# A change to a kernel

A Trainium2 kernel in Tile. Each change is traced through the code before it is run; then its result is given, and at the end why.

## The inputs

From the reference program:

~~~python
D_MODEL = 1024
BATCH = 1
SEQ = 1024
DEPTH = 1
CHUNK = 64
HEAD_DIM = 64
D_A = 384
HEADS_A = D_A // HEAD_DIM
D_B = 256
HEADS_B = D_B // HEAD_DIM
D_C = 384
HEADS_C = D_C // HEAD_DIM
D_MIX = D_A + D_B + D_C
IN_COLS = 2 * D_A + 3 * D_B + 2 * D_C
CONV_A_WIDTH = 31
CONV_B_WIDTH = 3
SG_BLOCK = 128
PEER_HEADS = 8
D_KEY = 256
N_KEYS = 128
N_EXPERTS = N_KEYS * N_KEYS
TOPK = 16
PEER_BLOCK = 128
PLE_DIM = 256
EPS = 1e-6
kernel_name = "hybrid_conv_sgmlp_peer_trunk"
_drawn_inputs = setup_inputs
def setup_inputs(seed: int = 0) -> dict:
    key = jax.random.key(seed)
    ks = jax.random.split(key, 24)
    L, D = DEPTH, D_MODEL
    nrm = lambda k, shp, sc: jax.random.normal(k, shp, jnp.float32) * sc
    gain = lambda k, shp: 1.0 + 0.05 * jax.random.normal(k, shp, jnp.float32)
    return {
        "x": nrm(ks[0], (BATCH, SEQ, D), 1.0),
        "p": nrm(ks[1], (DEPTH, BATCH, SEQ, PLE_DIM), 1.0),
        "g_mix": gain(ks[2], (L, D)),
        "w_in": nrm(ks[3], (L, D, IN_COLS), D ** -0.5),
        "conv_a_w": nrm(ks[4], (L, CONV_A_WIDTH, D_A), CONV_A_WIDTH ** -0.5),
        "conv_a_b": nrm(ks[5], (L, D_A), 0.02),
        "ln_a_g": gain(ks[6], (L, D_A)),
        "ln_a_b": nrm(ks[7], (L, D_A), 0.02),
        "conv_b_w": nrm(ks[8], (L, CONV_B_WIDTH, D_B), CONV_B_WIDTH ** -0.5),
        "ln_c_g": gain(ks[9], (L, D_C)),
        "ln_c_b": nrm(ks[10], (L, D_C), 0.02),
        "w_s": nrm(ks[11], (L, HEADS_C, SG_BLOCK, SG_BLOCK), 0.5 * SG_BLOCK ** -0.5),
        "b_s": gain(ks[12], (L, HEADS_C, SG_BLOCK)),
        "w_out": nrm(ks[13], (L, D_MIX, D), D_MIX ** -0.5),
        "g_ffn": gain(ks[14], (L, D)),
        "w_q": nrm(ks[15], (L, D, PEER_HEADS * D_KEY), D ** -0.5),
        "sub_keys": nrm(ks[16], (L, PEER_HEADS, 2, N_KEYS, D_KEY // 2), (D_KEY // 2) ** -0.5),
        "expert_u": nrm(ks[17], (L, N_EXPERTS, D), D ** -0.5),
        "expert_v": nrm(ks[18], (L, N_EXPERTS, D), 0.1),
        "g_ple": gain(ks[19], (L, D)),
        "w_pe": nrm(ks[20], (L, PLE_DIM, D), PLE_DIM ** -0.5),
        "w_pg": nrm(ks[21], (L, D, D), D ** -0.5),
        "g_final": gain(ks[22], (D,)),
    }
def setup_inputs(seed=0):
    import zlib
    import numpy as np
    out = dict(_drawn_inputs(seed))
    spreads = {}
    factors = {'conv_a_b': 4.803,
     'ln_a_g': 3.258,
     'ln_a_b': 8.0,
     'ln_c_g': 5.779,
     'ln_c_b': 23.134,
     'b_s': 2.678,
     'g_ffn': 6.657,
     'g_ple': 38.203}
    for name, (base, spread) in spreads.items():
        noise = np.random.default_rng([zlib.crc32(name.encode()), seed]).standard_normal(out[name].shape)
        drawn = base * np.exp(spread * noise) if base else spread * noise
        out[name] = __import__('jax').numpy.asarray(drawn.astype(out[name].dtype))
    for name, factor in factors.items():
        out[name] = (out[name] * factor).astype(out[name].dtype)
    return out
~~~

## The kernel

This version passes the check below.

~~~python
from contextlib import ExitStack
import concourse.bass as bass
import concourse.tile as tile
from concourse import mybir
from concourse._compat import with_exitstack
from concourse.masks import make_identity
F32 = mybir.dt.float32
F32R = mybir.dt.float32r
BF = mybir.dt.bfloat16
I32 = mybir.dt.int32
U32 = mybir.dt.uint32
AF = mybir.ActivationFunctionType
OP = mybir.AluOpType
AX = mybir.AxisListType
P = 128
D = 1024
S = 1024
EPS = 1e-6
NEG = -3.4028234663852886e38
NH = 8
K = 16
@with_exitstack
def trunk(ctx: ExitStack, tc: tile.TileContext, x, pT, w_inF, w_inV, chan, ln_c, w_sT, b_s, w_out, g_row,
          w_q, skT, expert_u, expert_uT, expert_v, w_pe, w_pg, out):
    nc = tc.nc
    const = ctx.enter_context(tc.tile_pool(name="const", bufs=1))
    small = ctx.enter_context(tc.tile_pool(name="small", bufs=4))
    pick = ctx.enter_context(tc.tile_pool(name="pick", bufs=4))
    dram = ctx.enter_context(tc.tile_pool(name="dram", bufs=1, space=bass.MemoryType.DRAM))
    def row_const(pool, name, src, i, n):
        t = pool.tile([P, n], F32, name=name, bufs=1)
        nc.sync.dma_start(t, bass.AP(tensor=src.tensor, offset=src.offset + i * n, ap=[[0, P], [1, n]]))
        return t
    ident = const.tile([P, P], F32, name="ident")
    make_identity(nc, ident)
    half = const.tile([P, 8], F32, name="half")
    nc.vector.memset(half, -0.5)
    eps = const.tile([P, 1], F32, name="eps")
    nc.vector.memset(eps, EPS)
    ch = const.tile([P, chan.shape[1]], F32, name="ch")
    nc.sync.dma_start(ch, chan)
    o = 93
    conv_a_b, ln_a_g, ln_a_b = ch[:, o:o + 3], ch[:, o + 3:o + 6], ch[:, o + 6:o + 9]
    conv_b_w = ch[:, o + 9:o + 15]
    g_mix, g_ple = ch[:, o + 15:o + 23], ch[:, o + 23:o + 31]
    g_ffn = row_const(const, "g_ffn", g_row, 0, D)
    rB = const.tile([P, 8], F32, name="rB")
    UAT, RATE = 6, 3
    FG, BG = 3, 7
    DENSE = (1, 2, 3, 4)
    EARLY = 0
    GATHER = (0, 5, 6, 7)
    UE, WR = 1, 8
    NA = len(DENSE)
    TABLE = DENSE
    NT = len(TABLE)
    h1d = [dram.tile([P, D], F32, name=f"h1d{t}") for t in range(8)]
    h2d = {t: dram.tile([P, D], F32, name=f"h2d{t}") for t in GATHER}
    nTd = dram.tile([P, 8, NA * P], F32, name="nTd")
    TG = 32
    Wd = {t: dram.tile([P, P // TG, P, TG], F32, name=f"Wd{t}") for t in TABLE}
    fctx = ExitStack()
    work = fctx.enter_context(tc.tile_pool(name="work", bufs=2))
    gath = fctx.enter_context(tc.tile_pool(name="gathF", bufs=FG))
    group = fctx.enter_context(tc.tile_pool(name="group", bufs=1))
    wstream = fctx.enter_context(tc.tile_pool(name="wstream", bufs=2))
    rowp = fctx.enter_context(tc.tile_pool(name="rowp", bufs=2))
    fconst = fctx.enter_context(tc.tile_pool(name="fconst", bufs=1))
    wbp = fctx.enter_context(tc.tile_pool(name="wbp", bufs=2))
    psum = fctx.enter_context(tc.tile_pool(name="psum", bufs=2, space=bass.MemoryType.PSUM))
    blk = fconst.tile([P, P], F32, name="blk")
    iota = fconst.tile([P, P], F32, name="iota")
    nc.gpsimd.iota(iota, pattern=[[1, P]], base=0, channel_multiplier=0, allow_small_or_imprecise_dtypes=True)
    iotaP = psum.tile([P, P], F32, name="iotaP", bufs=1)
    nc.vector.tensor_copy(iotaP, iota)
    nc.vector.memset(blk, 0.0)
    nc.vector.memset(blk[0:64, 0:64], 1.0 / 64)
    nc.vector.memset(blk[64:128, 64:128], 1.0 / 64)
    HB = 4
    iota16 = fconst.tile([P, K, HB * K], BF, name="iota16")
    nc.gpsimd.iota(iota16, pattern=[[1, K], [0, HB * K]], base=0, channel_multiplier=0,
                   allow_small_or_imprecise_dtypes=True)
    lnc = fconst.tile([P, 2, 384], F32, name="lnc")
    nc.sync.dma_start(lnc, bass.AP(tensor=ln_c.tensor, offset=ln_c.offset, ap=[[0, P], [384, 2], [1, 384]]))
    wsT = fconst.tile([P, 6, P], F32, name="wsT")
    nc.sync.dma_start(wsT, w_sT)
    nc.vector.memset(wsT[64:128, :, 0:64], 0.0)
    bs = fconst.tile([P, 3, P], F32, name="bs")
    for h in range(2):
        nc.sync.dma_start(bs[h * 64:h * 64 + 64],
                          bass.AP(tensor=b_s.tensor, offset=b_s.offset + h * P, ap=[[0, 64], [2 * P, 3], [1, P]]))
    halo_a = fconst.tile([P, 3, 30], F32, name="halo_a")
    nc.vector.memset(halo_a, 0.0)
    halo_b = fconst.tile([P, 2, 2], F32, name="halo_b")
    nc.vector.memset(halo_b, 0.0)
    def rms(h, junk, tag, r=None, eng=nc.vector):
        ss = small.tile([P, 2], F32, name="ss" + tag)
        nc.scalar.activation(junk, h, AF.Square, accum_out=ss[:, 0:1])
        eng.tensor_scalar(ss[:, 1:2], ss[:, 0:1], 1.0 / D, EPS, op0=OP.mult, op1=OP.add)
        if r is None:
            r = small.tile([P, 1], F32, name="r" + tag)
        nc.gpsimd.tensor_tensor(r, ss[:, 1:2], half[:, 0:1], op=OP.pow)
        return r
    def transpose_rows(dst, src, g=None, tag="mm"):
        for c0 in range(0, 8, 4):
            pt = psum.tile([P, 4, P], F32, name=tag)
            for c in range(4):
                nc.tensor.transpose(pt[:, c], src[:, (c0 + c) * P:(c0 + c + 1) * P], ident)
            if g is None:
                nc.scalar.copy(dst[:, c0:c0 + 4], pt)
            else:
                for c in range(4):
                    nc.scalar.activation(dst[:, c0 + c], pt[:, c], AF.Copy, scale=g[:, c0 + c:c0 + c + 1])
    picks, keys, weights = {}, {}, {}
    def mix_in(t0, nt):
        T = nt * P
        aT = group.tile([P, 8, T], F32, name="aT")
        for t in range(nt):
            a = rowp.tile([P, D], F32, name="a")
            nc.sync.dma_start(a, x[(t0 + t) * P:(t0 + t + 1) * P])
            r = rms(a, rowp.tile([P, D], BF, name="junk1", bufs=1), "1")
            nc.scalar.activation(a, a, AF.Copy, scale=r)
            transpose_rows(aT[:, :, t * P:(t + 1) * P], a, g_mix, tag="z")
        yT = group.tile([P, 8, T], F32, name="yT")
        def zchunks(*js):
            pz = psum.tile([P, 2, T], F32, name="z")
            for i, j in enumerate(js):
                w = wstream.tile([P, 8, P], F32, name="w1", bufs=2)
                nc.sync.dma_start(w, w_inF[j])
                for c in range(8):
                    nc.tensor.matmul(pz[:, i], w[:, c], aT[:, c], start=c == 0, stop=c == 7)
            return [pz[:, i] for i in range(len(js))]
        yas, accs = [], []
        for j in range(3):
            pg, pv = zchunks(3 + j, j)
            sg = work.tile([P, T], F32, name="sg")
            nc.scalar.activation(sg, pg, AF.Sigmoid)
            ya = work.tile([P, 30 + T], F32, name="ya", bufs=3)
            nc.scalar.copy(ya[:, 0:30], halo_a[:, j])
            nc.vector.tensor_mul(ya[:, 30:], pv, sg)
            nc.scalar.copy(halo_a[:, j], ya[:, T:T + 30])
            yas.append(ya)
        for j in range(3):
            acc = work.tile([P, T], F32, name="cacc", bufs=3)
            nc.scalar.activation(acc, yas[j][:, 0:T], AF.Identity, scale=ch[:, j * 31:j * 31 + 1],
                                 bias=conv_a_b[:, j:j + 1])
            accs.append(acc)
        for k in range(1, 31):
            for j in range(3):
                nc.vector.scalar_tensor_tensor(accs[j], yas[j][:, k:k + T], ch[:, j * 31 + k:j * 31 + k + 1],
                                               accs[j], op0=OP.mult, op1=OP.add)
        for j in range(2):
            pc, px = zchunks(8 + j, 10 + j)
            cg = work.tile([P, T], F32, name="sg")
            nc.scalar.copy(cg, pc)
            m = work.tile([P, 2 + T], F32, name="mb")
            nc.scalar.copy(m[:, 0:2], halo_b[:, j])
            nc.vector.tensor_mul(m[:, 2:], px, cg)
            nc.scalar.copy(halo_b[:, j], m[:, T:T + 2])
            acc = work.tile([P, T], F32, name="bacc")
            nc.scalar.activation(acc, m[:, 0:T], AF.Copy, scale=conv_b_w[:, j * 3:j * 3 + 1])
            for k in range(1, 3):
                nc.vector.scalar_tensor_tensor(acc, m[:, k:k + T], conv_b_w[:, j * 3 + k:j * 3 + k + 1], acc,
                                               op0=OP.mult, op1=OP.add)
            pb, = zchunks(6 + j)
            nc.vector.tensor_mul(yT[:, 3 + j], pb, acc)
        vn = group.tile([P, nt, 384], F32, name="vn")
        for s in range(3):
            wv = wstream.tile([P, 8, P], F32, name="w1", bufs=2)
            nc.sync.dma_start(wv, w_inV[s])
            for t in range(nt):
                pv = psum.tile([P, 2, 64], F32, name="z")
                for c in range(8):
                    nc.tensor.matmul(pv, aT[:, c, t * P:(t + 1) * P], wv[:, c], start=c == 0, stop=c == 7)
                nc.scalar.copy(vn[:, t, s * P:s * P + P], pv.rearrange("p h c -> p (h c)"))
        for t in range(nt):
            st = small.tile([P, 4, 6], F32, name="st")
            vc = vn[:, t].rearrange("p (h c) -> p h c", h=6)
            nc.vector.tensor_reduce(st[:, 0], vc, axis=AX.X, op=OP.add)
            nc.vector.tensor_scalar(st[:, 1], st[:, 0], 1.0 / 64, None, op0=OP.mult)
            nc.vector.tensor_sub(vc, vc, st[:, 1, :, None].to_broadcast([P, 6, 64]))
            sq = work.tile([P, 6, 64], F32, name="vsq", bufs=1)
            nc.scalar.activation(sq, vc, AF.Square)
            nc.vector.tensor_reduce(st[:, 2], sq, axis=AX.X, op=OP.add)
            nc.vector.tensor_scalar(st[:, 3], st[:, 2], 1.0 / 64, EPS, op0=OP.mult, op1=OP.add)
            rv = small.tile([P, 6], F32, name="rv")
            nc.gpsimd.tensor_tensor(rv, st[:, 3], half[:, 0:6], op=OP.pow)
            nc.vector.tensor_mul(vc, vc, rv[:, :, None].to_broadcast([P, 6, 64]))
            nc.vector.tensor_mul(vn[:, t], vn[:, t], lnc[:, 0])
            nc.vector.tensor_add(vn[:, t], vn[:, t], lnc[:, 1])
        for js in ((0, 1), (2,)):
            for j, pu in zip(js, zchunks(*[12 + j for j in js])):
                u = work.tile([P, nt, P], F32, name="sg")
                nc.scalar.copy(u.rearrange("p a b -> p (a b)"), pu)
                pm = psum.tile([P, nt, P], F32, name="z")
                for t in range(nt):
                    for h in range(2):
                        hh = 2 * j + h
                        nc.tensor.matmul(pm[h * 64:h * 64 + 64, t], vn[:, t, hh * 64:hh * 64 + 64], wsT[:, hh],
                                         start=True, stop=True)
                mx = work.tile([P, nt, P], F32, name="bacc")
                nc.vector.tensor_add(mx, pm, bs[:, j:j + 1].to_broadcast([P, nt, P]))
                nc.vector.tensor_mul(yT[:, 5 + j].rearrange("p (a b) -> p a b", a=nt), mx, u)
        for j in range(3):
            acc = accs[j]
            pm = psum.tile([P, 2, T], F32, name="z")
            nc.tensor.matmul(pm[:, 0], blk, acc, start=True, stop=True)
            xc = work.tile([P, T], F32, name="xc")
            nc.vector.tensor_sub(xc, acc, pm[:, 0])
            sq = work.tile([P, T], F32, name="csq")
            nc.scalar.activation(sq, xc, AF.Square)
            nc.tensor.matmul(pm[:, 1], blk, sq, start=True, stop=True)
            rs = work.tile([P, T], F32, name="csq")
            nc.scalar.activation(rs, pm[:, 1], AF.Sqrt, bias=eps)
            nc.vector.reciprocal(rs, rs)
            nc.vector.tensor_mul(xc, xc, rs)
            nc.scalar.activation(yT[:, j], xc, AF.Silu, bias=ln_a_b[:, j:j + 1], scale=ln_a_g[:, j:j + 1])
        return yT
    def mix_out(t0, nt, yT):
        T = nt * P
        nT = group.tile([P, 8, T], F32, name="nT")
        hs = rowp.tile([P, nt, D], F32, name="h", bufs=1)
        nc.sync.dma_start(hs, x[t0 * P:(t0 + nt) * P].rearrange("(t p) d -> p t d", p=P))
        for s in range(8):
            w = wstream.tile([P, 8, P], F32, name="wo", bufs=2)
            nc.sync.dma_start(w, w_out[s])
            po = psum.tile([P, nt, P], F32, name="mm")
            for t in range(nt):
                for c in range(8):
                    nc.tensor.matmul(po[:, t], yT[:, c, t * P:(t + 1) * P], w[:, c], start=c == 0, stop=c == 7)
            h = hs[:, :, s * P:s * P + P]
            nc.vector.tensor_add(h, po, h)
            fill()
        for t in range(nt):
            h = hs[:, t]
            nc.sync.dma_start(h1d[t0 + t], h)
            r = rms(h, rowp.tile([P, D], BF, name="junk2", bufs=1), "2", rB[:, t0 + t:t0 + t + 1])
            nc.vector.scalar_tensor_tensor(h, h, r, g_ffn, op0=OP.mult, op1=OP.mult)
            transpose_rows(nT[:, :, t * P:(t + 1) * P], h)
        own = [t for t in range(nt) if t0 + t in DENSE]
        if own:
            a0 = DENSE.index(t0 + own[0]) * P
            nc.sync.dma_start(nTd[:, :, a0:a0 + len(own) * P], nT[:, :, own[0] * P:(own[-1] + 1) * P])
        return nT
    def choose(t0, nt, nT):
        T = nt * P
        top = []
        for t in range(nt):
            tv = work.tile([P, 2, NH, K], F32, name="tv")
            ti = work.tile([P, 2, NH, K], U32, name="ti")
            top.append((tv, ti))
        for h in range(NH):
            pq = psum.tile([P, 2, T], F32, name="mm")
            sk = wstream.tile([P, 2, P], F32, name="sk", bufs=2)
            nc.sync.dma_start(sk, skT[:, 2 * h:2 * h + 2])
            for side in range(2):
                w = wstream.tile([P, 8, P], F32, name="w3", bufs=2)
                nc.sync.dma_start(w, w_q[2 * h + side])
                for c in range(8):
                    nc.tensor.matmul(pq[:, side], w[:, c], nT[:, c], start=c == 0, stop=c == 7)
            q = work.tile([P, 2, T], F32, name="q", bufs=1)
            nc.scalar.copy(q, pq)
            ps = psum.tile([P, nt, 2, P], F32, name="mm")
            s = work.tile([P, nt, 2, P], F32, name="s")
            for t in range(nt):
                for side in range(2):
                    nc.tensor.matmul(ps[:, t, side], q[:, side, t * P:(t + 1) * P], sk[:, side],
                                     start=True, stop=True)
            nc.scalar.copy(s, ps)
            for t in range(nt):
                tv, ti = top[t]
                for side in range(2):
                    top16(tv[:, side, h], ti[:, side, h], s[:, t, side])
            fill()
        for t in range(nt):
            picks[t0 + t] = select(t0 + t, *top[t])
    filler, n_gt = [], [0]
    def fill():
        for _ in range(RATE):
            while filler:
                if next(filler[0], None) is None:
                    filler.pop(0)
                    continue
                break
    def top16(v, i, s):
        nc.vector.max(v[:, 0:8], s)
        nc.vector.max_index(i[:, 0:8], v[:, 0:8], s)
        s2 = work.tile([P, s.shape[1]], F32, name="s2", bufs=4)
        nc.vector.match_replace(s2, v[:, 0:8], s, NEG)
        nc.vector.max(v[:, 8:16], s2)
        nc.vector.max_index(i[:, 8:16], v[:, 8:16], s2)
    def select(t, tv, ti):
        cand = work.tile([P, NH, 80], F32, name="cand", bufs=1)
        v1, v2 = tv[:, 0], tv[:, 1]
        nc.vector.tensor_add(cand[:, :, 0:16], v1[:, :, 0:1].to_broadcast([P, NH, 16]), v2)
        nc.vector.tensor_add(cand[:, :, 16:72].rearrange("p h (i j) -> p h i j", i=7),
                             v1[:, :, 1:8, None].to_broadcast([P, NH, 7, 8]),
                             v2[:, :, None, 0:8].to_broadcast([P, NH, 7, 8]))
        nc.vector.tensor_add(cand[:, :, 72:80], v1[:, :, 8:16], v2[:, :, 0:1].to_broadcast([P, NH, 8]))
        vals = work.tile([P, NH, K], F32, name="vals")
        pos = work.tile([P, NH, K], U32, name="pos")
        for h in range(NH):
            top16(vals[:, h], pos[:, h], cand[:, h])
        f = work.tile([P, 5, NH * K], BF, name="pf")
        p_ = pos.rearrange("p h k -> p (h k)")
        sh = work.tile([P, NH * K], U32, name="sh")
        nc.vector.tensor_scalar(sh, p_, 3, None, op0=OP.logical_shift_right)
        nc.vector.tensor_copy(f[:, 0], p_)
        nc.vector.tensor_scalar(f[:, 1], sh, -1.0, 0.0, op0=OP.add, op1=OP.max)
        nc.vector.scalar_tensor_tensor(f[:, 1], f[:, 0], -64.0, f[:, 1], op0=OP.add, op1=OP.max)
        ib = work.tile([P, 2, NH * K], BF, name="ib")
        nc.vector.tensor_copy(ib[:, 0], f[:, 1])
        nc.vector.tensor_scalar(f[:, 2], f[:, 1], 8.0, 8.0, op0=OP.mult, op1=OP.add)
        nc.vector.scalar_tensor_tensor(f[:, 2], f[:, 1], 64.0, f[:, 2], op0=OP.add, op1=OP.min)
        nc.vector.tensor_scalar(f[:, 3], f[:, 1], 0.0, 8.0, op0=OP.is_equal, op1=OP.mult)
        nc.vector.tensor_sub(f[:, 4], f[:, 0], f[:, 2])
        nc.vector.tensor_add(ib[:, 1], f[:, 4], f[:, 3])
        own = work if t in GATHER else wbp
        e = own.tile([P, 2, NH * K], F32, name="e", bufs=2 if t in GATHER else 5)
        for side in range(2):
            for h0 in range(0, NH, HB):
                c = slice(h0 * K, (h0 + HB) * K)
                tb = work.tile([P, K, HB, K], BF, name="tb", bufs=1)
                nc.scalar.copy(tb, ti[:, side, h0:h0 + HB].rearrange("p h i -> p i h")[:, :, :, None]
                               .to_broadcast([P, K, HB, K]))
                oh = work.tile([P, K, HB * K], BF, name="oh", bufs=2)
                nc.vector.tensor_tensor(oh, iota16, ib[:, side, None, c].to_broadcast([P, K, HB * K]), op=OP.is_equal)
                nc.vector.tensor_tensor(oh, oh, tb.rearrange("p i h k -> p i (h k)"), op=OP.mult)
                for w in (8, 4, 2):
                    nc.vector.tensor_add(oh[:, 0:w], oh[:, 0:w], oh[:, w:2 * w])
                nc.vector.tensor_add(e[:, side, c], oh[:, 0], oh[:, 1])
        own = wbp if t in DENSE else pick
        gate = own.tile([P, NH, K], F32, name="gate", bufs=4)
        nc.vector.tensor_sub(gate, vals, vals[:, :, 0:1].to_broadcast([P, NH, K]))
        nc.scalar.activation(gate, gate, AF.Exp)
        gs = small.tile([P, 2, NH], F32, name="gs")
        nc.vector.tensor_reduce(gs[:, 0], gate, axis=AX.X, op=OP.add)
        nc.vector.reciprocal(gs[:, 1], gs[:, 0])
        nc.vector.tensor_mul(gate, gate, gs[:, 1, :, None].to_broadcast([P, NH, K]))
        gate = gate.rearrange("p h k -> p (h k)")
        keys[t] = e
        if t in DENSE:
            return None, gate
        idx = pick.tile([P, NH * K], I32, name="idx")
        nc.vector.scalar_tensor_tensor(idx, e[:, 0], 128.0, e[:, 1], op0=OP.mult, op1=OP.add)
        return idx, gate
    def gate_table(t):
        e, gate = keys[t], picks[t][1]
        gT = wbp.tile([P, P], F32, name="gT", bufs=1)
        eT = wbp.tile([P, 2, P], F32, name="eT", bufs=1)
        pe = psum.tile([P, 4, P], F32, name="gt", bufs=3)
        nc.tensor.transpose(pe[:, 0], gate, ident)
        for side in range(2):
            nc.tensor.transpose(pe[:, 1 + side], e[:, side], ident)
        nc.scalar.copy(gT, pe[:, 0])
        mT = wbp.tile([P, P], F32, name="mT", bufs=1)
        nc.scalar.activation(mT, pe[:, 0], AF.Copy, scale=-1.0)
        nc.scalar.copy(eT, pe[:, 1:3])
        for g in range(P // TG):
            st = wbp.tile([P, P, TG], F32, name="st")
            for q in range(0, TG, 4):
                c = g * TG + q
                n_gt[0] += 1
                oh1 = wbp.tile([P, 4, P], F32, name="oh1", bufs=2)
                nc.vector.tensor_tensor(oh1, iotaP[:, None, :].to_broadcast([P, 4, P]),
                                        eT[:, 0, c:c + 4, None].to_broadcast([P, 4, P]), op=OP.is_equal)
                oh2 = wbp.tile([P, 4, P], F32, name="oh2", bufs=2)
                for k in range(4):
                    k2, gk = eT[:, 1, c + k:c + k + 1], gT[:, c + k:c + k + 1]
                    if n_gt[0] % 2:
                        nc.gpsimd.tensor_scalar(oh2[:, k], iota, k2, gk, op0=OP.is_equal, op1=OP.mult)
                    else:
                        nc.scalar.activation(oh2[:, k], iota, AF.Square, scale=-1.0, bias=k2)
                        nc.scalar.activation(oh2[:, k], oh2[:, k], AF.Relu, bias=gk, scale=mT[:, c + k:c + k + 1])
                pw = psum.tile([P, P, 4], F32, name="gt", bufs=3)
                for k in range(4):
                    nc.tensor.matmul(pw[:, :, k], oh2[:, k], oh1[:, k], start=True, stop=True)
                nc.scalar.copy(st[:, :, q:q + 4], pw)
                if q % 8:
                    yield True
            nc.sync.dma_start(Wd[t][:, g], st)
    def dense():
        T = NA * P
        NG = 4
        nT = []
        nh = dhold.tile([P, 8, T], F32R, name="nh", bufs=1)
        nl = dhold.tile([P, 8, T], F32R, name="nl", bufs=1)
        for c in range(8):
            raw = da.tile([P, T], F32, name="ah" if c % 2 else "al")
            nc.sync.dma_start(raw, nTd[:, c])
            nc.scalar.copy(nh[:, c], raw)
            nc.vector.tensor_sub(nl[:, c], raw, nh[:, c].bitcast(F32))
        vraw, a_s, ws = {}, {}, {}
        def u_stage(b):
            if b % NG == 0:
                w = dw.tile([P, T // TG, NG, TG], F32, name="w")
                for i, t in enumerate(DENSE):
                    nc.sync.dma_start(w[:, i * (P // TG):(i + 1) * (P // TG)], Wd[t][:, :, b:b + NG])
                ws[b // NG] = w
            u = du.tile([P, 8, P], F32, name="u")
            nc.sync.dma_start(u, expert_uT[b])
            uh = du.tile([P, 8, P], F32R, name="uh")
            nc.scalar.copy(uh, u)
            ul = du.tile([P, 8, P], F32R, name="ul")
            nc.gpsimd.tensor_tensor(ul, u, uh.bitcast(F32), op=OP.subtract)
            v = dv.tile([P, D], F32, name="v")
            nc.sync.dma_start(v, expert_v[b * P:(b + 1) * P])
            for s in range(2):
                vh = dv.tile([P, 512], F32R, name="vh", bufs=NG * 2 + 1)
                nc.scalar.copy(vh, v[:, s * 512:s * 512 + 512])
                vl = dv.tile([P, 512], F32R, name="vl", bufs=NG * 2 + 1)
                nc.gpsimd.tensor_tensor(vl, v[:, s * 512:s * 512 + 512], vh.bitcast(F32), op=OP.subtract)
                vraw[b, s] = vh, vl
            ph = psum.tile([P, T], F32, name="z")
            for c in range(8):
                nc.tensor.matmul(ph, uh[:, c], nh[:, c], start=c == 0, stop=False)
                nc.tensor.matmul(ph, uh[:, c], nl[:, c], start=False, stop=False)
                nc.tensor.matmul(ph, ul[:, c], nh[:, c], start=False, stop=c == 7)
            nc.scalar.activation(ph, ph, AF.Gelu_apprx_tanh)
            wv = ws[b // NG][:, :, b % NG]
            nc.vector.tensor_mul(ph.rearrange("p (g t) -> p g t", t=TG), ph.rearrange("p (g t) -> p g t", t=TG), wv)
            ah = da.tile([P, T], F32R, name="ah")
            nc.scalar.copy(ah, ph)
            al = da.tile([P, T], F32R, name="al")
            nc.vector.tensor_sub(al, ph, ah.bitcast(F32))
            a_s[b] = ah, al
        def v_stage(g):
            order = [(s, t) for s in range(2) for t in range(NT)]
            if g == P // NG - 1:
                order.sort(key=lambda st: st[1])
            for s, t in order:
                po = psum.tile([P, 512], F32, name="mm")
                for i in range(NG):
                    b = g * NG + i
                    ah, al = a_s[b]
                    vh, vl = vraw[b, s]
                    c = slice(t * P, (t + 1) * P)
                    nc.tensor.matmul(po, ah[:, c], vh, start=i == 0, stop=False)
                    nc.tensor.matmul(po, ah[:, c], vl, start=False, stop=False)
                    nc.tensor.matmul(po, al[:, c], vh, start=False, stop=i == NG - 1)
                o_ = accA[:, t, s * 512:s * 512 + 512]
                nc.vector.tensor_add(o_, po, o_)
        NB = P
        for b in range(NG):
            u_stage(b)
        for g in range(NB // NG):
            if g + 1 < NB // NG:
                u_stage(NG * (g + 1))
            v_stage(g)
            if g + 1 < NB // NG:
                for i in range(1, NG):
                    u_stage(NG * (g + 1) + i)
    KB = 32
    acts, ns = {}, {}
    def u_step(t, b, front=False):
        idx, gate = picks[t]
        if (t, front) not in ns:
            h = gath.tile([P, D], F32, name="hrow", bufs=1)
            nc.sync.dma_start(h, h1d[t])
            n = h if front else psumG.tile([P, D], F32, name="nP")
            nc.scalar.activation(n, h, AF.Copy, scale=rB[:, t:t + 1])
            nc.vector.tensor_mul(n, n, g_ffn)
            ns[t, front] = n
        dots = small.tile([P, KB], F32, name="dots", bufs=2)
        for k in range(b * KB, (b + 1) * KB):
            ug = gath.tile([P, D], F32, name="g")
            nc.gpsimd.indirect_dma_start(out=ug, out_offset=None, in_=expert_u,
                                         in_offset=bass.IndirectOffsetOnAxis(ap=idx[:, k:k + 1], axis=0))
            nc.vector.scalar_tensor_tensor(ug, ug, 1.0, ns[t, front], op0=OP.mult, op1=OP.mult,
                                           accum_out=dots[:, k - b * KB:k - b * KB + 1])
        if t == EARLY:
            if b == 0:
                weights[t] = pick.tile([P, P], F32, name="wm", bufs=1)
            act = weights[t][:, b * KB:(b + 1) * KB]
        else:
            act = small.tile([P, KB], F32, name="act", bufs=4)
        nc.scalar.activation(act, dots, AF.Gelu_apprx_tanh)
        nc.gpsimd.tensor_tensor(act, act, gate[:, b * KB:(b + 1) * KB], op=OP.mult)
        acts[t, b] = act
    def experts(tiles):
        steps = [(t, b) for t in tiles for b in range(P // KB)]
        accs = {}
        def v_step(t, b):
            idx, gate = picks[t]
            if b == 0:
                h = gath.tile([P, D], F32, name="hrow", bufs=1)
                nc.sync.dma_start(h, h1d[t])
                acc = psumG.tile([P, D], F32, name="accP")
                nc.scalar.copy(acc, h)
                accs[t] = acc
            acc, act = accs[t], acts.pop((t, b))
            for k in range(KB):
                vg = gath.tile([P, D], F32, name="g")
                kk = b * KB + k
                nc.gpsimd.indirect_dma_start(out=vg, out_offset=None, in_=expert_v,
                                             in_offset=bass.IndirectOffsetOnAxis(ap=idx[:, kk:kk + 1], axis=0))
                nc.vector.scalar_tensor_tensor(acc, vg, act[:, k:k + 1], acc, op0=OP.mult, op1=OP.add)
            if b == P // KB - 1:
                h = gath.tile([P, D], F32, name="hrow", bufs=1)
                nc.scalar.copy(h, acc)
                if t == GATHER[-1]:
                    return h
                nc.sync.dma_start(h2d[t], h)
        prev = None
        for st in steps:
            if st not in acts:
                u_step(*st)
            if prev is not None:
                v_step(*prev)
            prev = st
        return v_step(*prev)
    def back_in(t, h):
        a = rows.tile([P, D], F32, name="a")
        r = rms(h, a, "1", eng=nc.gpsimd)
        nc.scalar.activation(a, h, AF.Copy, scale=r)
        hi = rows.tile([P, 8, P], F32R, name="nTh")
        lo = rows.tile([P, 8, P], F32R, name="nTl")
        for c0 in range(0, 8, 4):
            pt = psum.tile([P, 4, P], F32, name="z")
            for c in range(4):
                nc.tensor.transpose(pt[:, c], a[:, (c0 + c) * P:(c0 + c + 1) * P], ident)
            nc.scalar.copy(hi[:, c0:c0 + 4], pt)
            nc.vector.tensor_sub(lo[:, c0:c0 + 4], pt, hi[:, c0:c0 + 4].bitcast(F32))
        return hi, lo
    def back_out(t, h, nT):
        pr = bk.tile([P, 2, P], F32, name="pT")
        nc.sync.dma_start(pr, pT[:, :, t * P:(t + 1) * P])
        ph = bk.tile([P, 2, P], F32R, name="pTh")
        nc.scalar.copy(ph, pr)
        pl = bk.tile([P, 2, P], F32R, name="pTl")
        nc.gpsimd.tensor_tensor(pl, pr, ph.bitcast(F32), op=OP.subtract)
        def product(s, a, w):
            po = psum.tile([P, 512], F32, name="mm")
            n = len(w[0])
            for c in range(n):
                for i, (x_, y_) in enumerate(((0, 0), (1, 0), (0, 1))):
                    nc.tensor.matmul(po, a[x_][:, c], w[s][c][y_], start=c == i == 0, stop=c == n - 1 and i == 2)
            return po
        for s in range(2):
            pg = product(s, nT, wpg)
            sg = bk.tile([P, 512], F32, name="sg")
            nc.scalar.activation(sg, pg, AF.Sigmoid)
            pe = product(s, (ph, pl), wpe)
            nc.vector.tensor_mul(sg, pe, sg)
            hs = h[:, s * 512:s * 512 + 512]
            nc.vector.tensor_add(hs, hs, sg)
        o_ = bk.tile([P, D], F32, name="o", bufs=1)
        r = rms(h, o_, "2", eng=nc.gpsimd)
        nc.vector.scalar_tensor_tensor(o_, h, r, g_final, op0=OP.mult, op1=OP.mult)
        nc.sync.dma_start(out[t * P:(t + 1) * P], o_)
    for t0, nt in ((0, 2), (2, 2), (4, 2), (6, 2)):
        yT = mix_in(t0, nt)
        choose(t0, nt, mix_out(t0, nt, yT))
        if t0 == UAT:
            for b in range(P // KB):
                u_step(EARLY, b, True)
        filler.extend(gate_table(t0 + t) for t in range(nt) if t0 + t in DENSE)
    while filler:
        fill()
    for b in range(UE):
        u_step(GATHER[1], b, True)
    fctx.close()
    psumG = ctx.enter_context(tc.tile_pool(name="psumG", bufs=1, space=bass.MemoryType.PSUM, reuse_waits="tile"))
    psum = ctx.enter_context(tc.tile_pool(name="psum2", bufs=2, space=bass.MemoryType.PSUM, reuse_waits="tile"))
    hold = ctx.enter_context(tc.tile_pool(name="hold", bufs=1, reuse_waits="tile"))
    gath = ctx.enter_context(tc.tile_pool(name="gath", bufs=BG, reuse_waits="tile"))
    accA = hold.tile([P, NT, D], F32, name="accA")
    for i, t in enumerate(TABLE):
        nc.sync.dma_start(accA[:, i], h1d[t])
    dctx = ExitStack()
    dhold = dctx.enter_context(tc.tile_pool(name="dhold", bufs=1, reuse_waits="tile"))
    du = dctx.enter_context(tc.tile_pool(name="du", bufs=2, reuse_waits="tile"))
    dw = dctx.enter_context(tc.tile_pool(name="dw", bufs=2, reuse_waits="tile"))
    da = dctx.enter_context(tc.tile_pool(name="da", bufs=5, reuse_waits="tile"))
    dv = dctx.enter_context(tc.tile_pool(name="dv", bufs=2, reuse_waits="tile"))
    dense()
    dctx.close()
    h_last = experts(GATHER)
    rows = ctx.enter_context(tc.tile_pool(name="rows", bufs=2, reuse_waits="tile"))
    wraw = ctx.enter_context(tc.tile_pool(name="wraw", bufs=WR, reuse_waits="tile"))
    wfirst = ctx.enter_context(tc.tile_pool(name="wfirst", bufs=1, reuse_waits="tile"))
    bk = ctx.enter_context(tc.tile_pool(name="bk", bufs=2, reuse_waits="tile"))
    def back_weight(pool, name, src, g=None):
        raw = wraw.tile([P, 512], F32, name="wr")
        nc.sync.dma_start(raw, src)
        hi = pool.tile([P, 512], F32R, name=name + "h", bufs=1)
        lo = pool.tile([P, 512], F32R, name=name + "l", bufs=1)
        if g is not None:
            nc.scalar.activation(raw, raw, AF.Copy, scale=g)
        nc.scalar.copy(hi, raw)
        nc.gpsimd.tensor_tensor(lo, raw, hi.bitcast(F32), op=OP.subtract)
        return hi, lo
    wpg = [[back_weight((wfirst, bk)[s], f"wpg{s}{c}", w_pg[s, :, c], g_ple[:, c:c + 1]) for c in range(8)] for s in range(2)]
    wpe = [[back_weight(bk, f"wpe{s}{c}", w_pe[:, c, s * 512:s * 512 + 512]) for c in range(2)] for s in range(2)]
    g_final = row_const(bk, "g_final", g_row, 1, D)
    prev = None
    for t in TABLE + GATHER:
        if t in TABLE:
            h = accA[:, TABLE.index(t)]
        elif t == GATHER[-1]:
            h = h_last
        else:
            h = bk.tile([P, D], F32, name="hb")
            nc.sync.dma_start(h, h2d[t])
        nT = back_in(t, h)
        if prev:
            back_out(*prev)
        prev = t, h, nT
    back_out(*prev)
def kernel(x, p, g_mix, w_in, conv_a_w, conv_a_b, ln_a_g, ln_a_b, conv_b_w, ln_c_g, ln_c_b, w_s, b_s, w_out,
           g_ffn, w_q, sub_keys, expert_u, expert_v, g_ple, w_pe, w_pg, g_final):
    import numpy as np
    import concourse.bacc as bacc
    from concourse.bass_utils import run_bass_kernel_spmd
    def col(a, n):
        a = a.reshape(-1, n, P)
        return a.transpose(2, 1, 0).reshape(P, -1)
    wi = w_in[0].reshape(8, P, 2304)
    arrays = {
        "x": x[0],
        "pT": p[0, 0].T.reshape(2, P, S).transpose(1, 0, 2),
        "w_inF": wi[:, :, :1920].reshape(8, P, 15, P).transpose(2, 1, 0, 3),
        "w_inV": wi[:, :, 1920:].reshape(8, P, 3, P).transpose(2, 1, 0, 3),
        "chan": np.concatenate([col(conv_a_w[0], 3), col(conv_a_b[0], 3), col(ln_a_g[0], 3), col(ln_a_b[0], 3),
                                col(conv_b_w[0], 2), col(g_mix[0], 8), col(g_ple[0], 8)], axis=1),
        "ln_c": np.stack([ln_c_g[0], ln_c_b[0]]),
        "w_sT": w_s[0].transpose(2, 0, 1),
        "b_s": b_s[0],
        "w_out": w_out[0].reshape(8, P, 8, P).transpose(2, 1, 0, 3),
        "g_row": np.stack([g_ffn[0], g_final]),
        "w_q": w_q[0].reshape(8, P, 16, P).transpose(2, 1, 0, 3),
        "skT": sub_keys[0].transpose(3, 0, 1, 2).reshape(P, 16, P),
        "expert_u": expert_u[0],
        "expert_uT": expert_u[0].reshape(P, P, 8, P).transpose(0, 3, 2, 1),
        "expert_v": expert_v[0],
        "w_pe": w_pe[0].reshape(2, P, D).transpose(1, 0, 2),
        "w_pg": w_pg[0].reshape(8, P, 2, 512).transpose(2, 1, 0, 3),
    }
    arrays = {k: np.ascontiguousarray(v) for k, v in arrays.items()}
    nc = bacc.Bacc("TRN2", target_bir_lowering=False, num_devices=1)
    args = [nc.dram_tensor(k, a.shape, mybir.dt.from_np(a.dtype), kind="ExternalInput").ap()
            for k, a in arrays.items()]
    out = nc.dram_tensor("out", (S, D), F32, kind="ExternalOutput").ap()
    with tile.TileContext(nc, schedule_with_timeline_sim=True) as tc:
        trunk(tc, *args, out)
    r = run_bass_kernel_spmd(nc, [arrays], core_ids=[0])
    return r.results[0]["out"].reshape(1, S, D)
~~~

## The check

Each version is built for the chip and then run in the instruction-level simulator with its race detector on. The run must end, and the outputs must be finite and agree with the reference within bounds. A version can fail by a data race, a semaphore race, a deadlock, NaN or inf, wrong values, a read of memory that it has not written, or a refusal by the build. The simulator fills memory that was never written with NaN and refuses most reads of bytes that still belong to an earlier tile. Tile gives a tile its slot at its first write; tiles of one tag take their slots in the order in which the code first writes them, while other ready work may be reordered; a deadlock over slots is found when the kernel is built. The race detector takes semaphore waits and drains, with what follows from them, as order. Queue order serves between TensorE's matmuls and transposes, except in the row-tile case below; on another engine it does not order a compute instruction's write after an earlier compute instruction's read, whatever the distance. It also counts as data races, when nothing orders them, two engines on one PSUM bank and 32-partition quadrant, reads included; two matmuls from different row tiles of one tiling mode into one bank and quadrant; and two Pool instructions in which different Q7 cores both read or both write the same 16 partitions, the cores being counted from each operand's start partition. A wait on an engine's compute instruction covers its earlier compute instructions. Most reads of SBUF or PSUM bytes last written under another tensor's name are refused, padding included.

## Change 1, to the kernel above

~~~diff
--- before.py
+++ after.py
@@ -71,8 +71,6 @@
     blk = fconst.tile([P, P], F32, name="blk")
     iota = fconst.tile([P, P], F32, name="iota")
     nc.gpsimd.iota(iota, pattern=[[1, P]], base=0, channel_multiplier=0, allow_small_or_imprecise_dtypes=True)
-    iotaP = psum.tile([P, P], F32, name="iotaP", bufs=1)
-    nc.vector.tensor_copy(iotaP, iota)
     nc.vector.memset(blk, 0.0)
     nc.vector.memset(blk[0:64, 0:64], 1.0 / 64)
     nc.vector.memset(blk[64:128, 64:128], 1.0 / 64)
@@ -111,7 +109,7 @@
             else:
                 for c in range(4):
                     nc.scalar.activation(dst[:, c0 + c], pt[:, c], AF.Copy, scale=g[:, c0 + c:c0 + c + 1])
-    picks, keys, weights = {}, {}, {}
+    picks, keys = {}, {}
     def mix_in(t0, nt):
         T = nt * P
         aT = group.tile([P, 8, T], F32, name="aT")
@@ -147,8 +145,9 @@
             accs.append(acc)
         for k in range(1, 31):
             for j in range(3):
-                nc.vector.scalar_tensor_tensor(accs[j], yas[j][:, k:k + T], ch[:, j * 31 + k:j * 31 + k + 1],
-                                               accs[j], op0=OP.mult, op1=OP.add)
+                eng = nc.gpsimd if j == 2 else nc.vector
+                eng.scalar_tensor_tensor(accs[j], yas[j][:, k:k + T], ch[:, j * 31 + k:j * 31 + k + 1],
+                                         accs[j], op0=OP.mult, op1=OP.add)
         for j in range(2):
             pc, px = zchunks(8 + j, 10 + j)
             cg = work.tile([P, T], F32, name="sg")
@@ -348,7 +347,7 @@
         e, gate = keys[t], picks[t][1]
         gT = wbp.tile([P, P], F32, name="gT", bufs=1)
         eT = wbp.tile([P, 2, P], F32, name="eT", bufs=1)
-        pe = psum.tile([P, 4, P], F32, name="gt", bufs=3)
+        pe = psum.tile([P, 4, P], F32, name="gt")
         nc.tensor.transpose(pe[:, 0], gate, ident)
         for side in range(2):
             nc.tensor.transpose(pe[:, 1 + side], e[:, side], ident)
@@ -362,7 +361,7 @@
                 c = g * TG + q
                 n_gt[0] += 1
                 oh1 = wbp.tile([P, 4, P], F32, name="oh1", bufs=2)
-                nc.vector.tensor_tensor(oh1, iotaP[:, None, :].to_broadcast([P, 4, P]),
+                nc.vector.tensor_tensor(oh1, iota[:, None, :].to_broadcast([P, 4, P]),
                                         eT[:, 0, c:c + 4, None].to_broadcast([P, 4, P]), op=OP.is_equal)
                 oh2 = wbp.tile([P, 4, P], F32, name="oh2", bufs=2)
                 for k in range(4):
@@ -372,7 +371,7 @@
                     else:
                         nc.scalar.activation(oh2[:, k], iota, AF.Square, scale=-1.0, bias=k2)
                         nc.scalar.activation(oh2[:, k], oh2[:, k], AF.Relu, bias=gk, scale=mT[:, c + k:c + k + 1])
-                pw = psum.tile([P, P, 4], F32, name="gt", bufs=3)
+                pw = psum.tile([P, P, 4], F32, name="gt")
                 for k in range(4):
                     nc.tensor.matmul(pw[:, :, k], oh2[:, k], oh1[:, k], start=True, stop=True)
                 nc.scalar.copy(st[:, :, q:q + 4], pw)
@@ -468,47 +467,41 @@
                                          in_offset=bass.IndirectOffsetOnAxis(ap=idx[:, k:k + 1], axis=0))
             nc.vector.scalar_tensor_tensor(ug, ug, 1.0, ns[t, front], op0=OP.mult, op1=OP.mult,
                                            accum_out=dots[:, k - b * KB:k - b * KB + 1])
-        if t == EARLY:
-            if b == 0:
-                weights[t] = pick.tile([P, P], F32, name="wm", bufs=1)
-            act = weights[t][:, b * KB:(b + 1) * KB]
-        else:
-            act = small.tile([P, KB], F32, name="act", bufs=4)
+        act = small.tile([P, KB], F32, name="act", bufs=4)
         nc.scalar.activation(act, dots, AF.Gelu_apprx_tanh)
         nc.gpsimd.tensor_tensor(act, act, gate[:, b * KB:(b + 1) * KB], op=OP.mult)
         acts[t, b] = act
-    def experts(tiles):
-        steps = [(t, b) for t in tiles for b in range(P // KB)]
-        accs = {}
-        def v_step(t, b):
-            idx, gate = picks[t]
-            if b == 0:
-                h = gath.tile([P, D], F32, name="hrow", bufs=1)
-                nc.sync.dma_start(h, h1d[t])
-                acc = psumG.tile([P, D], F32, name="accP")
-                nc.scalar.copy(acc, h)
-                accs[t] = acc
-            acc, act = accs[t], acts.pop((t, b))
-            for k in range(KB):
-                vg = gath.tile([P, D], F32, name="g")
-                kk = b * KB + k
-                nc.gpsimd.indirect_dma_start(out=vg, out_offset=None, in_=expert_v,
-                                             in_offset=bass.IndirectOffsetOnAxis(ap=idx[:, kk:kk + 1], axis=0))
-                nc.vector.scalar_tensor_tensor(acc, vg, act[:, k:k + 1], acc, op0=OP.mult, op1=OP.add)
-            if b == P // KB - 1:
-                h = gath.tile([P, D], F32, name="hrow", bufs=1)
-                nc.scalar.copy(h, acc)
-                if t == GATHER[-1]:
-                    return h
-                nc.sync.dma_start(h2d[t], h)
+    accs = {}
+    def v_step(t, b, front=False):
+        idx, gate = picks[t]
+        if b == 0:
+            h = gath.tile([P, D], F32, name="hrow", bufs=1)
+            nc.sync.dma_start(h, h1d[t])
+            acc = (psum if front else psumG).tile([P, D], F32, name="accP", bufs=1)
+            nc.scalar.copy(acc, h)
+            accs[t] = acc
+        acc, act = accs[t], acts.pop((t, b))
+        for k in range(KB):
+            vg = gath.tile([P, D], F32, name="g")
+            kk = b * KB + k
+            nc.gpsimd.indirect_dma_start(out=vg, out_offset=None, in_=expert_v,
+                                         in_offset=bass.IndirectOffsetOnAxis(ap=idx[:, kk:kk + 1], axis=0))
+            nc.vector.scalar_tensor_tensor(acc, vg, act[:, k:k + 1], acc, op0=OP.mult, op1=OP.add)
+        if b == P // KB - 1:
+            h = gath.tile([P, D], F32, name="hrow", bufs=1)
+            nc.scalar.copy(h, acc)
+            if t == GATHER[-1]:
+                return h
+            nc.sync.dma_start(h2d[t], h)
+    def experts(steps, front=False):
         prev = None
         for st in steps:
             if st not in acts:
-                u_step(*st)
+                u_step(*st, front)
             if prev is not None:
-                v_step(*prev)
+                v_step(*prev, front)
             prev = st
-        return v_step(*prev)
+        return v_step(*prev, front)
     def back_in(t, h):
         a = rows.tile([P, D], F32, name="a")
         r = rms(h, a, "1", eng=nc.gpsimd)
@@ -552,8 +545,7 @@
         yT = mix_in(t0, nt)
         choose(t0, nt, mix_out(t0, nt, yT))
         if t0 == UAT:
-            for b in range(P // KB):
-                u_step(EARLY, b, True)
+            experts([(EARLY, b) for b in range(P // KB)], True)
         filler.extend(gate_table(t0 + t) for t in range(nt) if t0 + t in DENSE)
     while filler:
         fill()
@@ -575,7 +567,7 @@
     dv = dctx.enter_context(tc.tile_pool(name="dv", bufs=2, reuse_waits="tile"))
     dense()
     dctx.close()
-    h_last = experts(GATHER)
+    h_last = experts([(t, b) for t in GATHER[1:] for b in range(P // KB)])
     rows = ctx.enter_context(tc.tile_pool(name="rows", bufs=2, reuse_waits="tile"))
     wraw = ctx.enter_context(tc.tile_pool(name="wraw", bufs=WR, reuse_waits="tile"))
     wfirst = ctx.enter_context(tc.tile_pool(name="wfirst", bufs=1, reuse_waits="tile"))
~~~

### Trace

1. The hunks in order.
- Front constants: `iotaP`, a PSUM tile of one bank, and its `tensor_copy` go.
- `weights` goes from the dict line.
- Conv A taps: for `j == 2` the accumulation moves from VectorE to `nc.gpsimd.scalar_tensor_tensor`, on `cacc`, `ya`, `ch`.
- `gate_table`: tag "gt" drops from `bufs=3` to the pool default 2 (both the `pe` and `pw` sites), and `oh1` reads `iota` in SBUF.
- `u_step`: tile "wm" goes; tile 0 now uses tag "act", 4 slots.
- `v_step` is lifted out of `experts`, with a `front` flag choosing `psum` or `psumG` for "accP", `bufs=1`. `experts` takes steps and `front`.
- Main loop: at `t0 == UAT`, four `u_step(EARLY, b, True)` become `experts([(EARLY, b) ...], True)`, so `v_step` of tile 0 runs in the front.
- After `dense()`: `experts` covers `GATHER[1:]` only.

2. PSUM in the front. Tags before: z 2, mm 2, gt 3, iotaP 1, which is 8 banks. After: z 2, mm 2, gt 2, and accP `[P, 1024]` fp32 at 4 KiB, two banks, one slot: 2+2+2+2 = 8. The Trainium skill's PSUM page gives 8 banks per partition. It fits exactly. In the back the pools hold nP 2, accP 2, z 2, mm 2, again 8, as before. No refusal for space.

3. `iota` in place of `iotaP`. The bytes are written by `nc.gpsimd.iota(iota, ...)` before any reader, under that name. Both inputs of the `oh1` compare are then SBUF tiles starting at partition 0, so no quadrant mismatch. The broadcast shape `[P, 4, P]` is unchanged. "gt" with two slots: `pe` is read by three ScalarE copies and then free; each `pw` is freed by `nc.scalar.copy(st..., pw)`. No tile of that tag waits on a later one, so two slots circulate.

4. The Pool taps. Operands are `accs[2]` (SBUF, `work`), `yas[2]` (SBUF) and `ch[:, 62+k]` (an SBUF `[P,1]` column). None is in PSUM, which the skill forbids to GpSimd. The first write is ScalarE's `activation(acc, ...)` with tap 0, and Tile tracks the dependency into Pool tap 1. Taps 1, 2, ..., 30 update the same 128 partitions in place, core k always on its own 16, so no cross-core access arises. Later readers (`nc.tensor.matmul(pm[:, 0], blk, acc)`) are on tracked tiles. Does Pool accept `scalar_tensor_tensor`? The Trainium skill does not say so for this instruction; a refusal there remains a small open chance.

5. Names. `v_step` uses `psum` when `front`; at the first call it is still the front pool, since the rebinding to "psum2" comes after `fctx.close()`. The conditional does not evaluate `psumG` when `front` is true. `accs` at trunk level is distinct from the local `accs` of `mix_in`. `h2d[0]` exists, since 0 is in `GATHER`. `picks[0]` is `(idx, gate)`, as 0 is not in `DENSE`. No use of `weights` remains.

6. "act" slots. Tile 0 takes four tiles, b = 0..3. `u_step(5, 0, True)` takes the fifth, which needs (0,0)'s release after `v_step(0, 0)`. That precedes it in the code, so the tag itself sets no cycle.

7. "hrow", `bufs=1`, in pool "gathF". Trip by hand of `experts([(0,0),(0,1),(0,2),(0,3)], True)`.
- st (0,0): `u_step(0, 0, True)`. `(0, True)` is not in `ns`, so hrow tile A is taken and `n = h if front`: A itself is the normalised row, stored by `ns[t, front] = n`. 32 gathers into "g" and 32 products read A.
- st (0,1): `u_step(0, 1, True)` reads A 32 more times. Then `v_step(0, 0, True)`: `b == 0`, so `h = gath.tile([P, D], F32, name="hrow", bufs=1)` asks for tile B of the same tag with `nc.sync.dma_start(h, h1d[t])`.
- st (0,2): `u_step(0, 2, True)` reads A again through `ns[t, front]`; st (0,3) does so too.

Question: can B get the only slot before A's last reader? A is released only after all its accessors, the last being product k = 127 in `u_step(0, 3, True)`. So B's load waits for that.

8. Could the scheduler simply bring the products of (0,2) and (0,3) forward, ahead of B? They need gathered rows `ug`, tag "g", with `FG` = 3 slots. Tiles of a tag are first written in code order: the 32 `vg` of `v_step(0, 0)` come before the `ug` of `u_step(0, 2)`. The vg gathers for kk = 0, 1, 2 may run, since they need only `idx`. Each slot is freed after `nc.vector.scalar_tensor_tensor(acc, vg, act[:, k:k + 1], acc, ...)`. That reads `acc`, first written by `nc.scalar.copy(acc, h)` with h = B. B is not loaded, so none of the three slots is returned. vg for kk = 3 waits, and every `ug` from k = 64 on stands behind it.

9. The circle: B's load waits on A's release; A's release waits on products k = 64..127; those wait on "g" slots; the slots wait on the vg accumulations; those wait on `acc`, which is copied from B. No reordering breaks it, because first-write order in "g" is fixed and 32 vg exceed 3 slots. In the earlier form all four front u steps ended before any other hrow request, so A was already finished with. In the back loop `n` is a `psumG` tile "nP", and the row tile is freed after one ScalarE copy, so the circle does not appear there.

10. Remaining places. `GATHER[1:]` in the back: `acts` already holds (5,0), so the skip holds, and `(5, False)` gets its own nP at b = 1. `h_last` comes from tile 7. `h2d[0]` would be written in the front and read in the back, the same DRAM tile, tracked.

11. Weighing. The slot cycle on "hrow" and "g" stands on every schedule and is met while the kernel is built. The only rival is a refusal of the Pool `scalar_tensor_tensor`, which no printed line supports. The forecast is a deadlock over slots.

Verdict before the run: it deadlocks (chance of passing: 3 in 100).

### Result

The version was refused by the build.

~~~text
ValueError: I-286: Engine Pool is invalid for TensorScalarPtr instruction. Must be DVE. A scalar_tensor_tensor runs only on the Vector engine (DVE), and the compiler refuses the program. Use nc.vector.scalar_tensor_tensor
  line 637, in kernel: trunk(tc, *args, out)
  line 545, in trunk: yT = mix_in(t0, nt)
  line 149, in mix_in: eng.scalar_tensor_tensor(accs[j], yas[j][:, k:k + T], ch[:, j * 31 + k:j * 31 + k + 1],
~~~

## Trying a fix

The message says that `scalar_tensor_tensor` runs only on the Vector engine. It points at the tap loop of `mix_in`, where the change sets `eng = nc.gpsimd if j == 2 else nc.vector`; the refusal comes while the first group is traced. Step 4 left this open and step 11 dismissed it. Every other printed `scalar_tensor_tensor` is on `nc.vector`. A repair can give Pool forms it already runs here: a `tensor_scalar` with a `[P, 1]` scalar and a `tensor_tensor`. The product can borrow tag "xc", which has the same shape and is used later in `mix_in`. Behind the refusal stands the circle of steps 7 to 9: the row load of `v_step(0, 0, True)` needs a slot other than "hrow". Tag "a" of `rowp` is idle once the last `mix_in` ends.

~~~diff
--- before.py
+++ after.py
@@ -146,7 +146,11 @@
         for k in range(1, 31):
             for j in range(3):
-                eng = nc.gpsimd if j == 2 else nc.vector
-                eng.scalar_tensor_tensor(accs[j], yas[j][:, k:k + T], ch[:, j * 31 + k:j * 31 + k + 1],
-                                         accs[j], op0=OP.mult, op1=OP.add)
+                wk = ch[:, j * 31 + k:j * 31 + k + 1]
+                if j == 2:
+                    tap = work.tile([P, T], F32, name="xc")
+                    nc.gpsimd.tensor_scalar(tap, yas[j][:, k:k + T], wk, None, op0=OP.mult)
+                    nc.gpsimd.tensor_tensor(accs[j], accs[j], tap, op=OP.add)
+                else:
+                    nc.vector.scalar_tensor_tensor(accs[j], yas[j][:, k:k + T], wk, accs[j], op0=OP.mult, op1=OP.add)
         for j in range(2):
             pc, px = zchunks(8 + j, 10 + j)
@@ -476,5 +480,5 @@
         idx, gate = picks[t]
         if b == 0:
-            h = gath.tile([P, D], F32, name="hrow", bufs=1)
+            h = rowp.tile([P, D], F32, name="a") if front else gath.tile([P, D], F32, name="hrow", bufs=1)
             nc.sync.dma_start(h, h1d[t])
             acc = (psum if front else psumG).tile([P, D], F32, name="accP", bufs=1)
~~~

Pool then gets only the two kinds of instruction it already runs in this kernel, with the same product and sum in fp32. Each "xc" slot is freed by its own add, so no cycle arises there. The front row load no longer waits for the normalised row, so `acc` is written and "g" circulates. SBUF does not grow, and PSUM stays at 8 banks. What remains is a form refused on Pool or a second fault hidden behind this one; passing is likelier. Chance of passing: 82 in 100.

The patched version passed the check.

The run confirms that the split tap builds on Pool and passes; the patched version was not run on a chip. For the check it cures the fault and gives up no part of the change: the `j == 2` taps stay on Pool. The move of the front row load to tag "a" was not run alone, so neither the circle nor the need for that hunk is proven. No other place needs mending. Splitting the tap was not the only repair: issuing the `j == 2` taps on `nc.vector` again would also remove this refusal, but it would take back that part of the change.

## Why change 1 failed

The build's refusal decides the case: an engine must have the instruction itself, and legal operands do not stand in for that. `accs[2]`, `yas[2]` and `ch` are all in SBUF, and the message names only the engine, so memory, shapes and placement play no part. Before the change taps 1 to 30 of all three channel groups were issued on `nc.vector`, which has the instruction.

On a chip. The build refuses this version, so no program exists and nothing reaches a chip.

The trace in hindsight. Step 4 checked the operands' placement but left the instruction's engine as "a small open chance"; step 11 then dismissed it as something "no printed line supports". In the kernel before the change every `scalar_tensor_tensor` is on `nc.vector`, while Pool's printed compute calls are `tensor_tensor`, `tensor_scalar` and `iota`. That pattern proves no rule, but it shows that the printed code had not issued the call on Pool before.

The ranking was also wrong. An illegal instruction stops the emission in `mix_in`; scheduling and slot allocation come when the TileContext exits, so a deadlock could not come first.

The circle of steps 7 to 9 recounts correctly from the code, but no run showed it.

To carry over. When a change moves an instruction to another engine, settle first whether that engine has the instruction at all, apart from where its operands lie; a refusal at emission precedes any slot deadlock.
